# A change to a kernel

A Trainium2 kernel in Tile. Each change is traced through the code before it is run; then its result is given, and at the end why.

## The inputs

From the reference program:

~~~python
D_MODEL = 1024
BATCH = 1
SEQ = 2048
DEPTH = 1
D_MIX = D_MODEL
D_MLSTM = D_MIX // 2
D_POOL = D_MIX - D_MLSTM
N_MLSTM_HEADS = 4
HEAD_DIM = D_MLSTM // N_MLSTM_HEADS
POOL_WINDOWS = (2, 4, 8, 16)
N_POOL_GROUPS = len(POOL_WINDOWS)
POOL_GROUP_DIM = D_POOL // N_POOL_GROUPS
N_DIRS = 2
N_GATE_COLS = N_DIRS * 2 * N_MLSTM_HEADS
D_IN_PROJ = 4 * D_MLSTM + N_GATE_COLS + D_POOL
D_FF = 4 * D_MODEL
CHUNK = 128
EPS = 1e-6
kernel_name = "hybrid_mlstm_pool_adaln_encoder"
_drawn_inputs = setup_inputs
def setup_inputs(seed: int = 0) -> dict:
    key = jax.random.key(seed)
    ks = jax.random.split(key, 17)
    f32 = jnp.float32
    H = N_MLSTM_HEADS
    def nrm(k, shape, scale):
        return jax.random.normal(k, shape, f32) * scale
    x = nrm(ks[0], (BATCH, SEQ, D_MODEL), 1.0)
    c = nrm(ks[1], (BATCH, D_MODEL), 1.0)
    w_ada = nrm(ks[2], (DEPTH, D_MODEL, 6 * D_MODEL), D_MODEL ** -0.5)
    b_ada = nrm(ks[3], (DEPTH, 6 * D_MODEL), 0.02)
    g_mix = 1.0 + nrm(ks[4], (DEPTH, D_MODEL), 0.05)
    w_in = nrm(ks[5], (DEPTH, D_MODEL, D_IN_PROJ), D_MODEL ** -0.5)
    b_igate = nrm(ks[6], (DEPTH, N_DIRS, H), 0.1)
    b_fgate = (jnp.broadcast_to(jnp.linspace(3.0, 6.0, H, dtype=f32), (DEPTH, N_DIRS, H))
               + nrm(ks[7], (DEPTH, N_DIRS, H), 0.1))
    g_head = 1.0 + nrm(ks[8], (DEPTH, D_MLSTM), 0.05)
    w_pool = nrm(ks[9], (DEPTH, N_POOL_GROUPS, POOL_GROUP_DIM, POOL_GROUP_DIM), POOL_GROUP_DIM ** -0.5)
    pool_scale = 1.0 + nrm(ks[10], (DEPTH, D_POOL), 0.1)
    w_out = nrm(ks[11], (DEPTH, D_MIX, D_MODEL), D_MIX ** -0.5)
    g_ffn = 1.0 + nrm(ks[12], (DEPTH, D_MODEL), 0.05)
    w_ff1 = nrm(ks[13], (DEPTH, D_MODEL, D_FF), D_MODEL ** -0.5)
    w_ff2 = nrm(ks[14], (DEPTH, D_FF, D_MODEL), D_FF ** -0.5)
    g_final = 1.0 + nrm(ks[15], (D_MODEL,), 0.05)
    return {"x": x, "c": c, "w_ada": w_ada, "b_ada": b_ada, "g_mix": g_mix, "w_in": w_in,
            "b_igate": b_igate, "b_fgate": b_fgate, "g_head": g_head, "w_pool": w_pool,
            "pool_scale": pool_scale, "w_out": w_out, "g_ffn": g_ffn, "w_ff1": w_ff1,
            "w_ff2": w_ff2, "g_final": g_final}
def setup_inputs(seed=0):
    import zlib
    import numpy as np
    out = dict(_drawn_inputs(seed))
    spreads = {}
    factors = {'b_igate': 8.0, 'g_head': 5.602}
    for name, (base, spread) in spreads.items():
        noise = np.random.default_rng([zlib.crc32(name.encode()), seed]).standard_normal(out[name].shape)
        drawn = base * np.exp(spread * noise) if base else spread * noise
        out[name] = __import__('jax').numpy.asarray(drawn.astype(out[name].dtype))
    for name, factor in factors.items():
        out[name] = (out[name] * factor).astype(out[name].dtype)
    return out
~~~

## The kernel

This version passes the check below.

~~~python
from contextlib import ExitStack
import concourse.bass as bass
import concourse.tile as tile
from concourse import mybir
from concourse.masks import make_identity
from concourse._compat import with_exitstack
F32 = mybir.dt.float32
F32R = mybir.dt.float32r
BF16 = mybir.dt.bfloat16
AF = mybir.ActivationFunctionType
ALU = mybir.AluOpType
PSUM = bass.MemoryType.PSUM
DRAM = bass.MemoryType.DRAM
P = 128
D = 1024
T = 2048
KT = D // P
NT = T // P
NB = T // 512
H = 4
DFF = 4096
NF = DFF // P
EPS = 1e-6
WIN = (2, 4, 8, 16)
NEG = -1.0e30
FILL_NUM, FILL_DEN = 1, 2
VG = 272
@with_exitstack
def block_kernel(ctx, tc, x, x_t, cb, w_ada, b_ada, g_mix, g_ffn, g_head, p_scale, w_col, w_vg,
                 w_v2, w_o, w_1, w_2, w_pool, b_gate, edge, g_fin, out):
    nc = tc.nc
    ve, sc, gp, pe, dma = nc.vector, nc.scalar, nc.gpsimd, nc.tensor, nc.sync.dma_start
    def asf(ap):
        return ap.bitcast(F32)
    const = ctx.enter_context(tc.tile_pool(name="const", bufs=1))
    big = ctx.enter_context(tc.tile_pool(name="big", bufs=8))
    wp = ctx.enter_context(tc.tile_pool(name="wp", bufs=2))
    dram = ctx.enter_context(tc.tile_pool(name="dram", bufs=1, space=DRAM))
    psA = ctx.enter_context(tc.tile_pool(name="psA", bufs=2, space=PSUM))
    def raw(name, n=D):
        t = wp.tile([P, D], F32, tag="raw", name=name, bufs=3)
        return t[:, :n]
    def evt(name):
        return wp.tile([P, 516], F32, tag="ev", name=name, bufs=3)
    def mm(name):
        return psA.tile([P, 512], F32, tag="mm", name=name)
    def tp(name):
        return psA.tile([P, 512], F32, tag="tp", name=name)
    ident = const.tile([P, P], F32, name="ident")
    make_identity(nc, ident)
    ones = const.tile([P, P], F32, name="ones")
    gp.memset(ones, 1.0)
    mhalf = const.tile([P, NT], F32, name="mhalf")
    gp.memset(mhalf, -0.5)
    def small(name, src, n):
        t = const.tile([P, n], F32, name=name)
        dma(t, src)
        return t
    c_bc = wp.tile([P, D], F32, tag="bc", name="c_bc", bufs=1)
    c_row = raw("c_row")[0:1]
    dma(c_row, cb)
    bada = small("bada", b_ada, 48)
    gmix = small("gmix", g_mix, KT)
    mod = const.tile([P, 48], F32, name="mod")
    s1 = const.tile([P, KT], F32, name="s1")
    s2 = const.tile([P, KT], F32, name="s2")
    G2 = const.tile([P, 2, P], F32, name="G2")
    rstd2 = const.tile([P, NT], F32, name="rstd2")
    def late_consts():
        return (small("gffn", g_ffn, KT), small("ghead", g_head, H), small("pscale", p_scale, 4),
                small("bgate", b_gate, 2), small("edgec", edge, 64))
    qT_d = [[dram.tile([P, 512], F32, name=f"qTd{h}_{b}") for b in range(NB)] for h in range(H)]
    kT_d = [[dram.tile([P, 512], F32, name=f"kTd{h}_{b}") for b in range(NB)] for h in range(H)]
    kw_d = [[dram.tile([P, 4, P], F32, name=f"kwd{h}_{b}") for b in range(NB)] for h in range(H)]
    v_d = [dram.tile([H, P, 4, 129], F32, name=f"vd{b}") for b in range(NB)]
    o_d = [dram.tile([P, H, 512], F32, name=f"od{b}") for b in range(NB)]
    hm_d = [dram.tile([P, H, 512], F32, name=f"hmd{b}") for b in range(NB)]
    yb_d = [dram.tile([P, 4, 512], F32, name=f"ybd{b}") for b in range(NB)]
    u_d = dram.tile([P, P], F32, name="ud")
    a_d = dram.tile([P, P], F32, name="ad")
    mod_d = dram.tile([48, P], F32, name="modd")
    wo_d = [dram.tile([P, D], F32, name=f"wod{g}") for g in range(4)]
    x1_d = [dram.tile([P, D], F32, name=f"x1d{i}") for i in range(NT)]
    def mod_col(j, w=None):
        if w is None:
            w = raw(f"ada{j}")
        dma(w, w_ada[j])
        ve.scalar_tensor_tensor(w, w, 1.0, c_bc, ALU.mult, ALU.mult, accum_out=mod[:, j:j + 1])
        ve.tensor_tensor(mod[:, j:j + 1], mod[:, j:j + 1], bada[:, j:j + 1], ALU.add)
    def rstd_of(dst, ss, n, name):
        m = dst.shape[1]
        gp.tensor_scalar(dst, ss, 1.0 / n, EPS, ALU.mult, ALU.add)
        gp.tensor_tensor(dst, dst, mhalf[:, :m], ALU.pow)
    Hh, Hl = [None] * NB, [None] * NB
    with tc.tile_pool(name="pv", bufs=1) as pv, tc.tile_pool(name="psV", bufs=2, space=PSUM) as psV:
        sgc = pv.tile([P, D], F32, tag="xt", name="sgc", bufs=4)
        for n in range(2):
            q = slice(512 * n, 512 * n + 512)
            ps = tp(f"c{n}")
            pe.matmul(ps, ones[0:1, :], c_row[:, q], start=True, stop=True)
            sc.activation(sgc[:, q], ps, AF.Sigmoid)
            ve.tensor_tensor(c_bc[:, q], ps, sgc[:, q], ALU.mult)
        def stats(i, t):
            ss = pv.tile([P, 1], F32, tag="ss", name=f"ss{i}", bufs=4)
            junk = evt(f"jk{i}").bitcast(BF16)
            sc.activation(junk[:, :D], t, AF.Square, accum_out=ss)
            rstd_of(ss, ss, D, f"r{i}")
            return ss
        def h_tiles(b):
            Hh[b] = big.tile([P, KT, 512], F32R, tag="big", name=f"Hh{b}")
            Hl[b] = big.tile([P, KT, 512], F32R, tag="big", name=f"Hl{b}")
        def first_block():
            ts = []
            for i in range(4):
                t = pv.tile([P, D], F32, tag="xt", name=f"xt{i}", bufs=4)
                dma(t, x[i * P:(i + 1) * P, :])
                ts.append(t)
            for i in range(4):
                ve.tensor_scalar(ts[i], ts[i], stats(i, ts[i]), None, ALU.mult)
            h_tiles(0)
            return ts
        def later_block(b):
            dg = evt(f"dg{b}")[:, :512].rearrange("p (j n) -> p j n", j=4)
            for j in range(4):
                i = 4 * b + j
                t = raw(f"xs{i}")
                dma(t, x[i * P:(i + 1) * P, :])
                ve.tensor_scalar(dg[:, j], ident, stats(i, t), None, ALU.mult)
            h_tiles(b)
            xk = []
            for q in range(4):
                t = pv.tile([P, 2, 512], F32, tag="xt", name=f"xk{b}_{q}", bufs=4)
                dma(t, x_t[b, 2 * q:2 * q + 2].rearrange("a p n -> p a n"))
                xk += [t[:, 0], t[:, 1]]
            return dg, xk
        def rms_rows(b, dg):
            ps = tp(f"rb{b}")
            for j in range(4):
                pe.matmul(ps[:, j * P:(j + 1) * P], ones, dg[:, j], start=True, stop=True)
            return ps
        def split_k(b, k, src):
            hf = pv.tile([P, 512], F32, tag="hf", name=f"hf{b}_{k}", bufs=2)
            sc.activation(hf, src, AF.Identity, bias=mod[:, k:k + 1], scale=s1[:, k:k + 1])
            sc.copy(Hh[b][:, k, :], hf)
            ve.tensor_tensor(Hl[b][:, k, :], hf, asf(Hh[b][:, k, :]), ALU.subtract)
        def norm_first(ts, k):
            ps = tp(f"xT{k}")
            for j in range(4):
                pe.transpose(ps[:, j * P:(j + 1) * P], ts[j][:, k * P:(k + 1) * P], ident)
            split_k(0, k, ps)
        def norm_later(b, rb, xk, k):
            ve.tensor_tensor(xk[k], xk[k], rb, ALU.mult)
            split_k(b, k, xk[k])
        vgh, vgl, v2h, v2l = [], [], [], []
        def vg_weights():
            for p2 in range(KT // 2):
                r = raw(f"vg{p2}", 2 * VG).rearrange("p (a n) -> p a n", a=2)
                dma(r, w_vg[:, 2 * p2:2 * p2 + 2, :])
                hh = pv.tile([P, 2, VG], F32R, name=f"vgh{p2}")
                hl = pv.tile([P, 2, VG], F32R, name=f"vgl{p2}")
                sc.copy(hh, r)
                ve.tensor_tensor(hl, r, asf(hh), ALU.subtract)
                vgh.extend((hh[:, 0], hh[:, 1]))
                vgl.extend((hl[:, 0], hl[:, 1]))
            for p4 in range(KT // 4):
                r = raw(f"v2{p4}").rearrange("p (a n) -> p a n", a=4)
                dma(r, w_v2[:, 4 * p4:4 * p4 + 4, :])
                hh = wp.tile([P, 4, 256], F32R, tag="whi", name=f"v2h{p4}")
                hl = wp.tile([P, 4, 256], F32R, tag="wlo", name=f"v2l{p4}")
                sc.copy(hh, r)
                gp.tensor_tensor(hl, r, asf(hh), ALU.subtract)
                v2h.extend(hh[:, a] for a in range(4))
                v2l.extend(hl[:, a] for a in range(4))
        vacc = {}
        def vg_mm(i, k):
            b, j = divmod(i, 4)
            if k == 0 and i == 2:
                vacc[i] = (mm(f"vgp{i}"), mm(f"v2p{i}"))
            elif k == 0:
                vacc[i] = (psV.tile([P, 512], F32, tag="vg", name=f"vgp{i}"),
                           psV.tile([P, 512], F32, tag="v2", name=f"v2p{i}"))
            pa, pb = vacc[i]
            hh, hl = Hh[b][:, k, j * P:(j + 1) * P], Hl[b][:, k, j * P:(j + 1) * P]
            st, en = k == 0, k == KT - 1
            pe.matmul(pa[:, :VG], hh, vgh[k], start=st, stop=False)
            pe.matmul(pb[:, :256], hh, v2h[k], start=st, stop=False)
            pe.matmul(pa[:, :VG], hh, vgl[k], start=False, stop=False)
            pe.matmul(pb[:, :256], hh, v2l[k], start=False, stop=False)
            pe.matmul(pa[:, :VG], hl, vgh[k], start=False, stop=en)
            pe.matmul(pb[:, :256], hl, v2h[k], start=False, stop=en)
        def vg_out(i):
            b, j = divmod(i, 4)
            pa, pb = vacc.pop(i)
            g = G2.rearrange("p w (d h c) -> p d w h c", d=2, h=H)[:, :, :, :, i]
            ve.tensor_copy(g, pa[:, 0:16].rearrange("p (d w h) -> p d w h", d=2, w=2))
            vt = evt(f"vt{i}").rearrange("p (h e) -> p h e", h=H)
            sc.copy(vt[:, 0:2, 0:P], pa[:, 16:VG].rearrange("p (h e) -> p h e", h=2))
            ve.tensor_copy(vt[:, 2:4, 0:P], pb[:, 0:256].rearrange("p (h e) -> p h e", h=2))
            gp.memset(vt[:, :, P:P + 1], 1.0)
            dma(v_d[b][:, :, j, :].rearrange("h p e -> p h e"), vt)
        for k in range(KT):
            if k % 2 == 0:
                ada = big.tile([P, 4, D], F32, tag="big", name=f"ada_{k}")
            mod_col(8 + k, ada[:, 2 * (k % 2)])
            mod_col(k, ada[:, 2 * (k % 2) + 1])
            if k == 0:
                ts = first_block()
            if k == 1:
                vg_weights()
                gffn, ghead, pscale, bgate, edgec = late_consts()
            ve.scalar_tensor_tensor(s1[:, k:k + 1], mod[:, 8 + k:9 + k], 1.0, gmix[:, k:k + 1],
                                    ALU.add, ALU.mult)
            norm_first(ts, k)
        for b in range(NB):
            if b + 1 < NB:
                dg, xk = later_block(b + 1)
            for j in range(4):
                for k in range(KT):
                    vg_mm(4 * b + j, k)
                    if j == 0 and k == 5 and b + 1 < NB:
                        rb = rms_rows(b + 1, dg)
                        for q in range(KT):
                            norm_later(b + 1, rb, xk, q)
                vg_out(4 * b + j)
    gstack = ExitStack()
    gc = gstack.enter_context(tc.tile_pool(name="gc", bufs=1))
    vcol = gc.tile([P, P], F32, name="vcol")
    wkcol = gc.tile([P, P], F32, name="wkcol")
    emcol = gc.tile([P, P], F32, name="emcol")
    decb = gc.tile([P, P], F32, name="decb")
    def gate_rows(pg):
        def gt(name, n=P):
            return pg.tile([P, n], F32, name=name)
        li, lf, b_, m_, t0 = gt("g_li"), gt("g_lf"), gt("g_b"), gt("g_m"), gt("g_t")
        ps = tp("gT")
        pe.transpose(ps[:, 0:P], G2[:, 0], ident)
        pe.transpose(ps[:, P:2 * P], G2[:, 1], ident)
        ve.tensor_scalar(li, ps[:, 0:P], bgate[:, 0:1], None, ALU.add)
        ve.tensor_scalar(lf, ps[:, P:2 * P], bgate[:, 1:2], None, ALU.add)
        sc.activation(t0, lf, AF.Abs)
        sc.activation(t0, t0, AF.Exp, scale=-1.0)
        sc.activation(t0, t0, AF.Ln, bias=1.0)
        ve.scalar_tensor_tensor(lf, lf, 0.0, t0, ALU.min, ALU.subtract)
        fw, bw = slice(0, 64), slice(64, 128)
        ve.tensor_tensor_scan(b_[fw], ones[fw], lf[fw], 0.0, ALU.mult, ALU.add)
        ve.tensor_tensor_scan(b_[bw, ::-1], ones[bw], lf[bw, ::-1], 0.0, ALU.mult, ALU.add)
        ve.tensor_tensor_scan(m_[fw], lf[fw], li[fw], NEG, ALU.add, ALU.max)
        ve.tensor_tensor_scan(m_[bw, ::-1], lf[bw, ::-1], li[bw, ::-1], NEG, ALU.add, ALU.max)
        lasts = gt("g_last", 2)
        ve.tensor_copy(lasts[fw, 0:1], b_[fw, P - 1:P])
        ve.tensor_copy(lasts[bw, 0:1], b_[bw, 0:1])
        ve.tensor_copy(lasts[fw, 1:2], m_[fw, P - 1:P])
        ve.tensor_copy(lasts[bw, 1:2], m_[bw, 0:1])
        yield
        ps = tp("gL")
        pe.transpose(ps[0:1, 0:P], lasts[:, 0:1], ident)
        pe.transpose(ps[0:1, P:2 * P], lasts[:, 1:2], ident)
        rows = pg.tile([1, 4, P], F32, name="g_rows")
        ve.tensor_copy(rows[:, 0:2, :], ps[0:1, 0:2 * P].rearrange("p (a n) -> p a n", a=2))
        gp.memset(rows[:, 3, :], 0.0)
        for h in range(H):
            r = slice(h * NT, (h + 1) * NT)
            ve.tensor_tensor_scan(rows[:, 2, r], rows[:, 0, r], rows[:, 1, r], 0.0, ALU.add, ALU.max)
            r = slice(64 + h * NT, 64 + (h + 1) * NT)
            ve.tensor_tensor_scan(rows[:, 2, r][:, ::-1], rows[:, 0, r][:, ::-1],
                                  rows[:, 1, r][:, ::-1], 0.0, ALU.add, ALU.max)
        r2 = rows[:, 2, :].rearrange("p (d h c) -> p d h c", d=2, h=H)
        r3 = rows[:, 3, :].rearrange("p (d h c) -> p d h c", d=2, h=H)
        ve.tensor_copy(r3[:, 0, :, 1:NT], r2[:, 0, :, 0:NT - 1])
        ve.tensor_copy(r3[:, 1, :, 0:NT - 1], r2[:, 1, :, 1:NT])
        yield
        ps = tp("gM")
        pe.transpose(ps[:, 0:1], rows[:, 3, :], ident[0:1, 0:1])
        mp = gt("g_mp", 1)
        ve.tensor_copy(mp, ps[:, 0:1])
        ve.scalar_tensor_tensor(m_, b_, mp, m_, ALU.add, ALU.max)
        u = lf
        v = li
        ve.tensor_tensor(v, li, b_, ALU.subtract)
        ve.tensor_tensor(u, b_, m_, ALU.subtract)
        dma(u_d, u)
        ul = gt("g_ul", 1)
        ve.tensor_copy(ul[fw], u[fw, P - 1:P])
        ve.tensor_copy(ul[bw], u[bw, 0:1])
        a = t0
        sc.activation(a, u, AF.Exp, bias=mp)
        dma(a_d, a)
        wk = b_
        sc.activation(wk, v, AF.Exp, bias=ul)
        sc.activation(m_, m_, AF.Exp, scale=-1.0)
        ve.tensor_copy(ul[fw], a[fw, P - 1:P])
        ve.tensor_copy(ul[bw], a[bw, 0:1])
        dg = lf
        yield
        ps = tp("gC")
        pe.transpose(ps[:, 0:P], v, ident)
        pe.transpose(ps[:, P:2 * P], wk, ident)
        pe.transpose(ps[:, 2 * P:3 * P], m_, ident)
        ve.tensor_copy(vcol, ps[:, 0:P])
        ve.tensor_copy(wkcol, ps[:, P:2 * P])
        ve.tensor_copy(emcol, ps[:, 2 * P:3 * P])
        dd = gt("g_dd")
        ve.tensor_scalar(dd, ident, ul, None, ALU.mult)
        yield
        ps = tp("gD")
        pe.matmul(ps[:, 0:P], ones, dd, start=True, stop=True)
        ve.tensor_copy(decb, ps[:, 0:P])
    def col_weights(ci):
        r = raw(f"wr{ci}").rearrange("p (k n) -> p k n", k=KT)
        dma(r, w_col[ci])
        hh = wp.tile([P, KT, P], F32R, tag="whi", name=f"wh{ci}")
        hl = wp.tile([P, KT, P], F32R, tag="wlo", name=f"wl{ci}")
        sc.copy(hh, r)
        ve.tensor_tensor(hl, r, asf(hh), ALU.subtract)
        return hh, hl
    def col_mm(ci, b, w):
        hh, hl = w
        ps = mm(f"c{ci}_{b}")
        for k in range(KT):
            pe.matmul(ps, hh[:, k], Hh[b][:, k], start=k == 0, stop=False)
            pe.matmul(ps, hh[:, k], Hl[b][:, k], start=False, stop=False)
            pe.matmul(ps, hl[:, k], Hh[b][:, k], start=False, stop=k == KT - 1)
            if k in (2, 5, 7):
                yield
        return ps
    def drain(g):
        while True:
            try:
                next(g)
            except StopIteration as e:
                return e.value
    W0 = {}
    def wq0():
        W0["q"] = col_weights(0)
    def mod_row(j0):
        return mod_d[j0:j0 + KT, :].rearrange("(o a) n -> o (a n)", o=1).broadcast_to([P, D])
    with tc.tile_pool(name="pu", bufs=2) as pu, tc.tile_pool(name="psU", bufs=2, space=PSUM) as psU:
        wpl = pu.tile([P, 4, P], F32, name="wpl", bufs=1)
        dma(wpl, w_pool)
        pgs = ExitStack()
        pg = pgs.enter_context(tc.tile_pool(name="pg", bufs=1))
        gates = gate_rows(pg)
        w = col_weights(12)
        for g in range(4):
            win = WIN[g]
            hw = win // 2
            u = pu.tile([P, T + 16], F32, tag="u", name=f"u{g}")
            gp.memset(u[:, 0:8], 0.0)
            gp.memset(u[:, T + 8:T + 16], 0.0)
            for b in range(NB):
                cg = col_mm(12 + g, b, w)
                while True:
                    try:
                        next(cg)
                    except StopIteration as e:
                        ps = e.value
                        break
                if b or g:
                    next(gates, None)
                sc.copy(u[:, 8 + 512 * b:8 + 512 * b + 512], ps)
            w = col_weights(13 + g) if g < 3 else wq0()
            s = pu.tile([P, T + 16], F32, tag="s", name=f"s{g}", bufs=1)
            n = T + 15
            ve.tensor_tensor(s[:, 0:n], u[:, 0:n], u[:, 1:n + 1], ALU.add)
            d = 2
            while d < win:
                n -= d
                ve.tensor_tensor(s[:, 0:n], s[:, 0:n], s[:, d:n + d], ALU.add)
                d *= 2
            s = s[:, 8 - hw:8 - hw + T]
            ve.tensor_tensor(s[:, 0:8], s[:, 0:8], edgec[:, 16 * g:16 * g + 8], ALU.mult)
            ve.tensor_tensor(s[:, T - 8:T], s[:, T - 8:T], edgec[:, 16 * g + 8:16 * g + 16], ALU.mult)
            ve.scalar_tensor_tensor(s, s, 1.0 / win, u[:, 8:8 + T], ALU.mult, ALU.subtract)
            for b in range(NB):
                dma(yb_d[b][:, g, :], s[:, 512 * b:512 * b + 512])
            wr = raw(f"wor{g}")
            dma(wr, w_o[4 + g])
            ve.tensor_scalar(wr, wr, pscale[:, g:g + 1], None, ALU.mult)
            for n in range(2):
                ps = psU.tile([P, 512], F32, tag="y", name=f"wof{g}_{n}")
                pe.matmul(ps, wpl[:, g], wr[:, 512 * n:512 * n + 512], start=True, stop=True)
                e = evt(f"woe{g}_{n}")[:, :512]
                sc.copy(e, ps)
                dma(wo_d[g][:, 512 * n:512 * n + 512], e)
            for j in range(8 * g, 8 * g + 8):
                mod_col(16 + j)
        pgs.close()
        for k in range(KT):
            ve.scalar_tensor_tensor(s2[:, k:k + 1], mod[:, 32 + k:33 + k], 1.0, gffn[:, k:k + 1],
                                    ALU.add, ALU.mult)
    with tc.tile_pool(name="ps_", bufs=2) as sp, tc.tile_pool(name="psS", bufs=1, space=PSUM) as psS:
        def q_proj(h):
            w = W0.pop("q") if h == 0 else col_weights(h)
            for b in range(NB):
                ps = yield from col_mm(h, b, w)
                e = evt(f"q{h}_{b}")[:, :512]
                sc.mul(e, ps, float(P) ** -0.5)
                dma(qT_d[h][b], e)
        def k_proj(h, C):
            w = col_weights(4 + h)
            def post(b, ps):
                vt = sp.tile([P, 4, 129], F32, tag="va", name=f"va{h}_{b}", bufs=2)
                dma(vt, v_d[b][h])
                e = evt(f"k{h}_{b}")[:, :512]
                sc.copy(e, ps)
                dma(kT_d[h][b], e)
                yield
                pt = tp(f"kn{h}_{b}")
                for j in range(4):
                    pe.transpose(pt[:, j * P:(j + 1) * P], e[:, j * P:(j + 1) * P], ident)
                pt = pt.rearrange("p (c e) -> p c e", c=4)
                r0 = h * NT + 4 * b
                kf = evt(f"kf{h}_{b}")[:, :512].rearrange("p (c e) -> p c e", c=4)
                kb = sp.tile([P, 4, P], F32, tag="kb", name=f"kb{h}_{b}", bufs=1)
                r1 = r0 + 64
                ve.tensor_tensor(kb, pt, wkcol[:, r1:r1 + 4].unsqueeze(2).broadcast_to([P, 4, P]), ALU.mult)
                ve.tensor_tensor(kf, pt, wkcol[:, r0:r0 + 4].unsqueeze(2).broadcast_to([P, 4, P]), ALU.mult)
                dma(kw_d[h][b], kf)
                yield
                for j0 in (3, 1):
                    kv = psS.tile([P, 2, 256], F32, tag="kv", name=f"kvb{h}_{4 * b + j0}")
                    for j in (j0, j0 - 1):
                        c = 4 * b + j
                        if c == 0:
                            break
                        kvj = kv[:, j0 - j, 0:129]
                        pe.matmul(kvj, kb[:, j], vt[:, j], start=True, stop=True)
                        Cn = sp.tile([P, 129], F32, tag="Cb", name=f"Cb{h}_{c}", bufs=17)
                        if c == NT - 1:
                            ve.tensor_copy(Cn, kvj)
                        else:
                            ve.scalar_tensor_tensor(Cn, C[c], decb[:, r1 + j:r1 + j + 1], kvj,
                                                    ALU.mult, ALU.add)
                        C[c - 1] = Cn
                    yield
            p = iter(())
            for b in range(NB - 1, -1, -1):
                g = col_mm(4 + h, b, w)
                while True:
                    try:
                        next(g)
                    except StopIteration as e:
                        ps = e.value
                        break
                    next(p, None)
                    yield
                for _ in p:
                    pass
                p = post(b, ps)
                next(p)
            for _ in p:
                yield
        def scan(h, Cb):
            X = {}
            def s0(c):
                b, j = divmod(c, 4)
                if c % 2 == 0:
                    sl = slice(j * P, (j + 2) * P)
                    q2 = sp.tile([P, 2, P], F32, tag="q2", name=f"q2{h}_{c}")
                    dma(q2.rearrange("p a n -> p (a n)"), qT_d[h][b][:, sl])
                    k2 = sp.tile([P, 2, P], F32, tag="k2", name=f"k2{h}_{c}")
                    dma(k2.rearrange("p a n -> p (a n)"), kT_d[h][b][:, sl])
                    w2 = sp.tile([P, 2, P], F32, tag="w2", name=f"w2{h}_{c}")
                    dma(w2, kw_d[h][b][:, j:j + 2, :])
                    v2 = sp.tile([P, 2, 129], F32, tag="v2", name=f"v2{h}_{c}")
                    dma(v2, v_d[b][h, :, j:j + 2, :])
                    for a in range(2):
                        X[c + a] = dict(q=q2[:, a], k=k2[:, a], w=w2[:, a], v=v2[:, a])
                W = sp.tile([P, 2, P], F32, tag="W", name=f"W{h}_{c}", bufs=4)
                A = sp.tile([P, 2, P], F32, tag="A", name=f"A{h}_{c}", bufs=4)
                r0 = h * NT + c
                dma(W, u_d.rearrange("(d r) n -> r d n", d=2)[r0:r0 + 1].broadcast_to([P, 2, P]))
                dma(A, a_d.rearrange("(d r) n -> r d n", d=2)[r0:r0 + 1].broadcast_to([P, 2, P]))
                X[c].update(W=W, A=A)
            def s1(c):
                x_ = X[c]
                W, A = x_["W"], x_["A"]
                r0 = h * NT + c
                gp.affine_select(W[:, 0], W[:, 0], pattern=[[1, P]], compare_op=ALU.is_ge, fill=NEG,
                                 base=0, channel_multiplier=-1)
                gp.affine_select(W[:, 1], W[:, 1], pattern=[[-1, P]], compare_op=ALU.is_ge, fill=NEG,
                                 base=0, channel_multiplier=1)
                sc.activation(W[:, 0], W[:, 0], AF.Exp, bias=vcol[:, r0:r0 + 1])
                sc.activation(W[:, 1], W[:, 1], AF.Exp, bias=vcol[:, 64 + r0:65 + r0])
                S = psS.tile([P, 512], F32, tag="S", name=f"S{h}_{c}")
                pe.matmul(S[:, 0:P], x_["k"], x_["q"], start=True, stop=True)
                ve.tensor_tensor(W, W, S[:, 0:P].unsqueeze(1).broadcast_to([P, 2, P]), ALU.mult)
                ve.tensor_tensor(A, A, x_["q"].unsqueeze(1).broadcast_to([P, 2, P]), ALU.mult)
            def s2(c):
                x_ = X[c]
                W, A, v = x_["W"], x_["A"], x_["v"]
                a = c % 2
                r0 = h * NT + c
                num = psS.tile([P, 2, 256], F32, tag="num", name=f"n{h}_{c}", bufs=2)
                Cf = X.get("C")
                pe.matmul(num[:, 0, 0:129], W[:, 0], v, start=True, stop=c == 0)
                if c > 0:
                    pe.matmul(num[:, 0, 0:129], A[:, 0], Cf, start=False, stop=True)
                pe.matmul(num[:, 1, 0:129], W[:, 1], v, start=True, stop=c == NT - 1)
                if c < NT - 1:
                    pe.matmul(num[:, 1, 0:129], A[:, 1], Cb[c], start=False, stop=True)
                    kv = psS.tile([P, 2, 256], F32, tag="kv", name=f"kvf{h}_{c}")[:, 0, 0:129]
                    pe.matmul(kv, x_["w"], v, start=True, stop=True)
                    Cn = sp.tile([P, 129], F32, tag="Cf", name=f"Cf{h}_{c}")
                    if c == 0:
                        ve.tensor_copy(Cn, kv)
                    else:
                        ve.scalar_tensor_tensor(Cn, Cf, decb[:, r0:r0 + 1], kv, ALU.mult, ALU.add)
                    X["C"] = Cn
                den = sp.tile([P, 2], F32, tag="den", name=f"den{h}_{c}")
                em = emcol.rearrange("p (d r) -> p d r", d=2)[:, :, r0:r0 + 1]
                ve.tensor_tensor(den.unsqueeze(2), num[:, :, P:P + 1], em, ALU.max)
                ve.scalar_tensor_tensor(den.unsqueeze(2), num[:, :, P:P + 1], -1.0, den.unsqueeze(2),
                                        ALU.mult, ALU.max)
                ve.reciprocal(den, den)
                if a == 0:
                    X["hm"] = sp.tile([P, 2, P], F32, tag="hm", name=f"hm{h}_{c}", bufs=2)
                    X["ss"] = sp.tile([P, 2], F32, tag="ss", name=f"hss{h}_{c}")
                hm, ss = X["hm"], X["ss"]
                ve.tensor_scalar(hm[:, a], num[:, 0, 0:P], den[:, 0:1], None, ALU.mult)
                ve.scalar_tensor_tensor(hm[:, a], num[:, 1, 0:P], den[:, 1:2], hm[:, a], ALU.mult, ALU.add)
                jk = sp.tile([P, P], BF16, tag="jk", name=f"jk{h}_{c}", bufs=1)
                sc.activation(jk, hm[:, a], AF.Square, accum_out=ss[:, a:a + 1])
                if a == 1:
                    rstd_of(ss, ss, P, f"hr{h}_{c}")
                    ve.tensor_tensor(hm, hm, ss.unsqueeze(2).broadcast_to([P, 2, P]), ALU.mult)
                    X[c]["hm"] = hm
            def s3(c):
                b, j = divmod(c, 4)
                hm = X[c]["hm"]
                pt = tp(f"hT{h}_{c}")
                pe.transpose(pt[:, 0:P], hm[:, 0], ident)
                pe.transpose(pt[:, P:2 * P], hm[:, 1], ident)
                if j == 1:
                    X["e"] = sp.tile([P, 512], F32, tag="hme", name=f"hme{h}_{b}", bufs=1)
                e = X["e"]
                sc.mul(e[:, (j - 1) * P:(j + 1) * P], pt[:, 0:2 * P], ghead[:, h:h + 1])
                if j == 3:
                    dma(hm_d[b][:, h, :], e)
            s0(0)
            s0(1)
            yield
            s1(0)
            for c in range(NT + 2):
                if c + 2 < NT:
                    s0(c + 2)
                if c + 1 < NT:
                    s1(c + 1)
                yield
                if c < NT:
                    s2(c)
                yield
                if 2 <= c and c % 2 == 1:
                    s3(c - 2)
                yield
        def o_proj(h):
            w = col_weights(8 + h)
            for b in range(NB):
                ps = yield from col_mm(8 + h, b, w)
                e = evt(f"o{h}_{b}")[:, :512]
                sc.copy(e, ps)
                dma(o_d[b][:, h, :], e)
        def chain(*gs):
            for g in gs:
                yield from g
        Cb = [None] * NT
        for _ in chain(q_proj(0), k_proj(0, Cb)):
            pass
        for h in range(H):
            Cn = [None] * NT
            if h + 1 < H:
                fill = chain(q_proj(h + 1), k_proj(h + 1, Cn))
            else:
                fill = chain(*(o_proj(i) for i in range(H)))
            n = 0
            for _ in scan(h, Cb):
                n += 1
                if n % FILL_DEN < FILL_NUM:
                    next(fill, None)
            if h + 1 == H:
                mt = tp("modT")
                pe.transpose(mt[0:48, 0:P], mod, ident)
                me = evt("modTe")
                sc.copy(me[0:48, 0:P], mt[0:48, 0:P])
                dma(mod_d, me[0:48, 0:P])
                gt1 = wp.tile([P, D], F32, tag="bc", name="gt1", bufs=1)
                dma(gt1, mod_row(16))
            for _ in fill:
                pass
            Cb = Cn
    gstack.close()
    def tile_T(src, i, dst_h, dst_l, j, pool):
        for q in range(2):
            pt = tp(f"h2T{i}_{q}")
            for r in range(4):
                k = 4 * q + r
                pe.transpose(pt[:, r * P:(r + 1) * P], src[:, k * P:(k + 1) * P], ident)
            hf = evt(f"h2f{i}_{q}")[:, :512]
            for r in range(4):
                k = 4 * q + r
                sc.activation(hf[:, r * P:(r + 1) * P], pt[:, r * P:(r + 1) * P], AF.Identity,
                              bias=mod[:, 24 + k:25 + k], scale=s2[:, k:k + 1])
            f3 = hf.rearrange("p (r n) -> p r n", r=4)
            hh = dst_h[:, 4 * q:4 * q + 4, j * P:(j + 1) * P]
            ve.tensor_copy(hh, f3)
            ve.tensor_tensor(dst_l[:, 4 * q:4 * q + 4, j * P:(j + 1) * P], f3, asf(hh), ALU.subtract)
    H2 = {}
    def h2_tiles(b):
        H2[b] = (big.tile([P, KT, 512], F32R, tag="big", name=f"H2h{b}"),
                 big.tile([P, KT, 512], F32R, tag="big", name=f"H2l{b}"))
    with tc.tile_pool(name="po", bufs=2) as po, tc.tile_pool(name="psO", bufs=4, space=PSUM) as psO:
        woh, wol = {}, {}
        for q in (1, 0):
            hh = big.tile([P, 4, D], F32R, tag="big", name=f"woh{q}")
            hl = big.tile([P, 4, D], F32R, tag="big", name=f"wol{q}")
            for r in range(4):
                w = raw(f"wo{q}_{r}")
                dma(w, w_o[r] if q == 0 else wo_d[r])
                sc.copy(hh[:, r], w)
                ve.tensor_tensor(hl[:, r], w, asf(hh[:, r]), ALU.subtract)
                woh[4 * q + r], wol[4 * q + r] = hh[:, r], hl[:, r]
        Y, XR = {}, {}
        def y_prep(i):
            b, j = divmod(i, 4)
            sl = slice(j * P, (j + 1) * P)
            yh = po.tile([P, KT, P], F32R, tag="yh", name=f"yh{i}")
            yl = po.tile([P, KT, P], F32R, tag="yl", name=f"yl{i}")
            yb = po.tile([P, 4, P], F32, tag="yb", name=f"yb{i}")
            dma(yb, yb_d[b][:, :, sl])
            sc.copy(yh[:, 4:8], yb)
            ve.tensor_tensor(yl[:, 4:8], yb, asf(yh[:, 4:8]), ALU.subtract)
            ob = po.tile([P, 4, P], F32, tag="ob", name=f"ob{i}")
            dma(ob, o_d[b][:, :, sl])
            sc.activation(ob, ob, AF.Sigmoid)
            hb = po.tile([P, 4, P], F32, tag="hb", name=f"hb{i}")
            dma(hb, hm_d[b][:, :, sl])
            ve.tensor_tensor(hb, hb, ob, ALU.mult)
            sc.copy(yh[:, 0:4], hb)
            ve.tensor_tensor(yl[:, 0:4], hb, asf(yh[:, 0:4]), ALU.subtract)
            Y[i] = yh, yl
        def out_mm(i):
            yh, yl = Y.pop(i)
            acc = [psO.tile([P, 512], F32, tag="o", name=f"op{i}_{n}") for n in range(2)]
            for q in range(KT):
                k = (q + 4) % KT
                st, en = q == 0, q == KT - 1
                for n in range(2):
                    pe.matmul(acc[n], yh[:, k], woh[k][:, n * 512:n * 512 + 512], start=st, stop=False)
                for n in range(2):
                    pe.matmul(acc[n], yh[:, k], wol[k][:, n * 512:n * 512 + 512], start=False, stop=False)
                for n in range(2):
                    pe.matmul(acc[n], yl[:, k], woh[k][:, n * 512:n * 512 + 512], start=False, stop=en)
            return acc
        def out_post(i, acc):
            xt = raw(f"xo{i}")
            dma(xt, x[i * P:(i + 1) * P, :])
            xr = po.tile([P, D], F32, tag="xr", name=f"xr{i}")
            for n in range(2):
                s_ = slice(n * 512, n * 512 + 512)
                ve.tensor_tensor(xr[:, s_], acc[n], gt1[:, s_], ALU.mult)
            ve.tensor_tensor(xt, xt, xr, ALU.add)
            dma(x1_d[i], xt)
            sc.activation(xr, xt, AF.Square, accum_out=rstd2[:, i:i + 1])
            rstd_of(rstd2[:, i:i + 1], rstd2[:, i:i + 1], D, f"r2{i}")
            if i < 8:
                ve.tensor_scalar(xr, xt, rstd2[:, i:i + 1], None, ALU.mult)
            XR[i] = xr
        y_prep(0)
        y_prep(1)
        for i in range(NT):
            acc = out_mm(i)
            out_post(i, acc)
            if i + 2 < NT:
                y_prep(i + 2)
            if 1 <= i <= 8:
                b, j = divmod(i - 1, 4)
                if j == 0:
                    h2_tiles(b)
                tile_T(XR[i - 1], i - 1, H2[b][0], H2[b][1], j, po)
    gfin = wp.tile([P, D], F32, tag="bc", name="gfin", bufs=1)
    dma(gfin, g_fin.broadcast_to([P, D]))
    with tc.tile_pool(name="pf", bufs=1) as pf, tc.tile_pool(name="psF", bufs=4, space=PSUM) as psF:
        gt2 = pf.tile([P, D], F32, name="gt2")
        dma(gt2, mod_row(40))
        def ff_weights(src, f, nm, pool, fold):
            r = raw(f"{nm}r{f}")
            dma(r, src[f])
            if fold:
                gp.tensor_tensor(r, r, gt2, ALU.mult)
            hh = pool.tile([P, D], F32R, tag="whi", name=f"{nm}h{f}", bufs=2)
            hl = pool.tile([P, D], F32R, tag="wlo", name=f"{nm}l{f}", bufs=2)
            sc.copy(hh, r)
            ve.tensor_tensor(hl, r, asf(hh), ALU.subtract)
            return hh, hl
        def h2_late(i):
            b, j = divmod(i, 4)
            if j == 0:
                h2_tiles(b)
            xr = raw(f"x1r{i}")
            dma(xr, x1_d[i])
            ve.tensor_scalar(xr, xr, rstd2[:, i:i + 1], None, ALU.mult)
            tile_T(xr, i, H2[b][0], H2[b][1], j, pf)
        def final(t, dst, parts=1):
            ss = pf.tile([P, 2], F32, tag="ss", name=f"fss{t}", bufs=2)
            junk = evt(f"fj{t}").bitcast(BF16)
            n = D // parts
            for p in range(parts):
                sc.activation(junk[:, :n], dst[:, p * n:p * n + n], AF.Square, accum_out=ss[:, p:p + 1])
            if parts == 2:
                ve.tensor_tensor(ss[:, 0:1], ss[:, 0:1], ss[:, 1:2], ALU.add)
            rstd_of(ss[:, 0:1], ss[:, 0:1], D, f"fr{t}")
            for p in range(parts):
                q = slice(p * n, p * n + n)
                ve.scalar_tensor_tensor(dst[:, q], dst[:, q], ss[:, 0:1], gfin[:, q], ALU.mult, ALU.mult)
                dma(out[t * P:(t + 1) * P, q], dst[:, q])
        todo = []
        NC = NF // 2
        for sb in range(2):
            acc = [big.tile([P, 4, D], F32, tag="big", name=f"acc{sb}_{n}") for n in range(2)]
            for i in range(8):
                dma(acc[i // 4][:, i % 4], x1_d[8 * sb + i])
            for fc in range(NC):
                ah, al = {}, {}
                w1 = [ff_weights(w_1, 2 * fc + e, f"a{sb}_", wp, False) for e in range(2)]
                w2 = [ff_weights(w_2, 2 * fc + e, f"b{sb}_", pf, True) for e in range(2)]
                for b in range(2):
                    hh, hl = H2[2 * sb + b]
                    for e in range(2):
                        wh, wl = (w.rearrange("p (k n) -> p k n", k=KT) for w in w1[e])
                        ps = mm(f"f{sb}_{fc}_{b}{e}")
                        for k in range(KT):
                            pe.matmul(ps, wh[:, k], hh[:, k], start=k == 0, stop=False)
                            pe.matmul(ps, wh[:, k], hl[:, k], start=False, stop=False)
                            pe.matmul(ps, wl[:, k], hh[:, k], start=False, stop=k == KT - 1)
                        t = evt(f"t{sb}_{fc}_{b}{e}")[:, :512]
                        sc.activation(t, ps, AF.Relu)
                        ve.scalar_tensor_tensor(t, ps, 0.0, t, ALU.max, ALU.mult)
                        ah[b, e] = pf.tile([P, 512], F32R, tag=f"ah{b}{e}", name=f"ah{sb}_{fc}_{b}{e}")
                        al[b, e] = pf.tile([P, 512], F32R, tag=f"al{b}{e}", name=f"al{sb}_{fc}_{b}{e}")
                        sc.copy(ah[b, e], t)
                        ve.tensor_tensor(al[b, e], t, asf(ah[b, e]), ALU.subtract)
                if sb == 0 and 2 <= fc < 6:
                    h2_late(6 + fc)
                for i in range(8):
                    b, j = divmod(i, 4)
                    sl = slice(j * P, (j + 1) * P)
                    ps = [psF.tile([P, 512], F32, tag="f2", name=f"g{sb}_{fc}_{i}{n}") for n in range(2)]
                    last = sb == 1 and fc == NC - 1 and i == 7
                    for ns in ((0,), (1,)) if last else ((0, 1),):
                        for e in range(2):
                            wh, wl = w2[e]
                            st, en = e == 0, e == 1
                            for n in ns:
                                pe.matmul(ps[n], ah[b, e][:, sl], wh[:, n * 512:n * 512 + 512], start=st, stop=False)
                            for n in ns:
                                pe.matmul(ps[n], ah[b, e][:, sl], wl[:, n * 512:n * 512 + 512], start=False, stop=False)
                            for n in ns:
                                pe.matmul(ps[n], al[b, e][:, sl], wh[:, n * 512:n * 512 + 512], start=False, stop=en)
                    dst = acc[b][:, j]
                    for n in range(2):
                        s_ = slice(n * 512, n * 512 + 512)
                        ve.tensor_tensor(dst[:, s_], ps[n], dst[:, s_], ALU.add)
                    if fc == NC - 1 and sb == 0:
                        if i % 2 == 0:
                            h2_late(12 + i // 2)
                        todo.append((i, dst))
                    elif fc == NC - 1:
                        final(8 + i, dst, 2 if last else 1)
                    elif todo and i % 4 == 3:
                        final(*todo.pop(0))
_OUT = (T, D)
def _layout(a):
    import numpy as np
    def cols(v):
        return np.ascontiguousarray(v.reshape(-1, P).T)
    w_in = a["w_in"][0].reshape(KT, P, 2576).transpose(1, 0, 2)
    order = list(range(0, 1024, P)) + list(range(1536, 2048, P)) + list(range(2064, 2576, P))
    edge = np.ones((4, 16), np.float32)
    for g, w in enumerate(WIN):
        h = w // 2
        for t in range(h):
            edge[g, t] = w / (t + h)
        for t in range(8):
            cnt = min(8 - t, h) + h
            edge[g, 8 + t] = w / cnt
    bg = np.stack([np.repeat(a["b_igate"][0].reshape(-1), NT),
                   np.repeat(a["b_fgate"][0].reshape(-1), NT)], axis=1)
    d = {
        "x": a["x"][0],
        "x_t": a["x"][0].T.reshape(KT, P, NB, 512).transpose(2, 0, 1, 3),
        "cb": a["c"],
        "w_ada": a["w_ada"][0].T.reshape(48, P, D),
        "b_ada": cols(a["b_ada"][0]),
        "g_mix": cols(a["g_mix"][0]),
        "g_ffn": cols(a["g_ffn"][0]),
        "g_head": cols(a["g_head"][0]),
        "p_scale": cols(a["pool_scale"][0]),
        "w_col": np.stack([w_in[:, :, o:o + P] for o in order]),
        "w_vg": np.concatenate([w_in[:, :, 2048:2064], w_in[:, :, 1024:1280]], axis=2),
        "w_v2": w_in[:, :, 1280:1536],
        "w_o": a["w_out"][0].reshape(KT, P, D),
        "w_1": a["w_ff1"][0].reshape(KT, P, NF, P).transpose(2, 1, 0, 3).reshape(NF, P, D),
        "w_2": a["w_ff2"][0].reshape(NF, P, D),
        "w_pool": a["w_pool"][0].transpose(2, 0, 1),
        "b_gate": bg,
        "edge": np.broadcast_to(edge.reshape(1, 64), (P, 64)),
        "g_fin": a["g_final"].reshape(1, D),
    }
    return {k: np.ascontiguousarray(v, dtype=v.dtype) for k, v in d.items()}
def kernel(**inputs):
    import numpy as np
    import concourse.bacc as bacc
    from concourse.bass_utils import run_bass_kernel_spmd
    nc = bacc.Bacc("TRN2", target_bir_lowering=False, num_devices=1)
    arrays, args = {}, []
    for name, v in _layout({k: np.asarray(v) for k, v in inputs.items()}).items():
        arrays[f"in_{name}"] = v
        args.append(nc.dram_tensor(f"in_{name}", v.shape, mybir.dt.from_np(v.dtype),
                                   kind="ExternalInput").ap())
    args.append(nc.dram_tensor("out_0_dram", _OUT, F32, kind="ExternalOutput").ap())
    with tile.TileContext(nc) as tc:
        block_kernel(tc, *args)
    r = run_bass_kernel_spmd(nc, [arrays], core_ids=[0])
    return r.results[0]["out_0_dram"].reshape(1, T, D)
~~~

## The check

Each version is built for the chip and then run in the instruction-level simulator with its race detector on. The run must end, and the outputs must be finite and agree with the reference within bounds. A version can fail by a data race, a semaphore race, a deadlock, NaN or inf, wrong values, a read of memory that it has not written, or a refusal by the build. The simulator fills memory that was never written with NaN and refuses most reads of bytes that still belong to an earlier tile. Tile gives a tile its slot at its first write; tiles of one tag take their slots in the order in which the code first writes them, while other ready work may be reordered; a deadlock over slots is found when the kernel is built.

## Change 1, to the kernel above

~~~diff
--- before.py
+++ after.py
@@ -50,7 +50,7 @@
     make_identity(nc, ident)
     ones = const.tile([P, P], F32, name="ones")
     gp.memset(ones, 1.0)
-    mhalf = const.tile([P, NT], F32, name="mhalf")
+    mhalf = const.tile([P, 4], F32, name="mhalf")
     gp.memset(mhalf, -0.5)
     def small(name, src, n):
         t = const.tile([P, n], F32, name=name)
@@ -68,7 +68,7 @@
     rstd2 = const.tile([P, NT], F32, name="rstd2")
     def late_consts():
         return (small("gffn", g_ffn, KT), small("ghead", g_head, H), small("pscale", p_scale, 4),
-                small("bgate", b_gate, 2), small("edgec", edge, 64))
+                small("bgate", b_gate, 2))
     qT_d = [[dram.tile([P, 512], F32, name=f"qTd{h}_{b}") for b in range(NB)] for h in range(H)]
     kT_d = [[dram.tile([P, 512], F32, name=f"kTd{h}_{b}") for b in range(NB)] for h in range(H)]
     kw_d = [[dram.tile([P, 4, P], F32, name=f"kwd{h}_{b}") for b in range(NB)] for h in range(H)]
@@ -101,7 +101,7 @@
             sc.activation(sgc[:, q], ps, AF.Sigmoid)
             ve.tensor_tensor(c_bc[:, q], ps, sgc[:, q], ALU.mult)
         def stats(i, t):
-            ss = pv.tile([P, 1], F32, tag="ss", name=f"ss{i}", bufs=4)
+            ss = rstd2[:, i:i + 1]
             junk = evt(f"jk{i}").bitcast(BF16)
             sc.activation(junk[:, :D], t, AF.Square, accum_out=ss)
             rstd_of(ss, ss, D, f"r{i}")
@@ -176,6 +176,8 @@
             b, j = divmod(i, 4)
             if k == 0 and i == 2:
                 vacc[i] = (mm(f"vgp{i}"), mm(f"v2p{i}"))
+            elif k == 0 and i == 3:
+                vacc[i] = (tp(f"vgp{i}"), psV.tile([P, 512], F32, tag="v2", name=f"v2p{i}"))
             elif k == 0:
                 vacc[i] = (psV.tile([P, 512], F32, tag="vg", name=f"vgp{i}"),
                            psV.tile([P, 512], F32, tag="v2", name=f"v2p{i}"))
@@ -207,7 +209,7 @@
                 ts = first_block()
             if k == 1:
                 vg_weights()
-                gffn, ghead, pscale, bgate, edgec = late_consts()
+                gffn, ghead, pscale, bgate = late_consts()
             ve.scalar_tensor_tensor(s1[:, k:k + 1], mod[:, 8 + k:9 + k], 1.0, gmix[:, k:k + 1],
                                     ALU.add, ALU.mult)
             norm_first(ts, k)
@@ -330,13 +332,15 @@
             except StopIteration as e:
                 return e.value
     W0 = {}
-    def wq0():
-        W0["q"] = col_weights(0)
+    def wk0():
+        W0["k"] = col_weights(4)
     def mod_row(j0):
         return mod_d[j0:j0 + KT, :].rearrange("(o a) n -> o (a n)", o=1).broadcast_to([P, D])
     with tc.tile_pool(name="pu", bufs=2) as pu, tc.tile_pool(name="psU", bufs=2, space=PSUM) as psU:
         wpl = pu.tile([P, 4, P], F32, name="wpl", bufs=1)
         dma(wpl, w_pool)
+        edgec = pu.tile([P, 64], F32, name="edgec", bufs=1)
+        dma(edgec, edge)
         pgs = ExitStack()
         pg = pgs.enter_context(tc.tile_pool(name="pg", bufs=1))
         gates = gate_rows(pg)
@@ -358,7 +362,7 @@
                 if b or g:
                     next(gates, None)
                 sc.copy(u[:, 8 + 512 * b:8 + 512 * b + 512], ps)
-            w = col_weights(13 + g) if g < 3 else wq0()
+            w = col_weights(13 + g) if g < 3 else wk0()
             s = pu.tile([P, T + 16], F32, tag="s", name=f"s{g}", bufs=1)
             n = T + 15
             ve.tensor_tensor(s[:, 0:n], u[:, 0:n], u[:, 1:n + 1], ALU.add)
@@ -389,16 +393,8 @@
             ve.scalar_tensor_tensor(s2[:, k:k + 1], mod[:, 32 + k:33 + k], 1.0, gffn[:, k:k + 1],
                                     ALU.add, ALU.mult)
     with tc.tile_pool(name="ps_", bufs=2) as sp, tc.tile_pool(name="psS", bufs=1, space=PSUM) as psS:
-        def q_proj(h):
-            w = W0.pop("q") if h == 0 else col_weights(h)
-            for b in range(NB):
-                ps = yield from col_mm(h, b, w)
-                e = evt(f"q{h}_{b}")[:, :512]
-                sc.mul(e, ps, float(P) ** -0.5)
-                dma(qT_d[h][b], e)
-        def k_proj(h, C):
-            w = col_weights(4 + h)
-            def post(b, ps):
+        def qk_proj(h, C):
+            def k_post(b, ps):
                 vt = sp.tile([P, 4, 129], F32, tag="va", name=f"va{h}_{b}", bufs=2)
                 dma(vt, v_d[b][h])
                 e = evt(f"k{h}_{b}")[:, :512]
@@ -433,9 +429,16 @@
                                                     ALU.mult, ALU.add)
                         C[c - 1] = Cn
                     yield
+            def q_post(b, ps):
+                e = evt(f"q{h}_{b}")[:, :512]
+                sc.mul(e, ps, float(P) ** -0.5)
+                dma(qT_d[h][b], e)
             p = iter(())
-            for b in range(NB - 1, -1, -1):
-                g = col_mm(4 + h, b, w)
+            wk_ = W0.pop("k") if h == 0 else col_weights(4 + h)
+            wq_ = col_weights(h)
+            for n in range(2 * NB):
+                is_k, b = n < NB, (NB - 1 - n) % NB
+                g = col_mm(4 + h if is_k else h, b, wk_ if is_k else wq_)
                 while True:
                     try:
                         next(g)
@@ -446,10 +449,11 @@
                     yield
                 for _ in p:
                     pass
-                p = post(b, ps)
-                next(p)
-            for _ in p:
-                yield
+                if is_k:
+                    p = k_post(b, ps)
+                    next(p)
+                else:
+                    q_post(b, ps)
         def scan(h, Cb):
             X = {}
             def s0(c):
@@ -564,12 +568,12 @@
             for g in gs:
                 yield from g
         Cb = [None] * NT
-        for _ in chain(q_proj(0), k_proj(0, Cb)):
+        for _ in qk_proj(0, Cb):
             pass
         for h in range(H):
             Cn = [None] * NT
             if h + 1 < H:
-                fill = chain(q_proj(h + 1), k_proj(h + 1, Cn))
+                fill = qk_proj(h + 1, Cn)
             else:
                 fill = chain(*(o_proj(i) for i in range(H)))
             n = 0
@@ -757,6 +761,9 @@
                             for n in ns:
                                 pe.matmul(ps[n], al[b, e][:, sl], wh[:, n * 512:n * 512 + 512], start=False, stop=en)
                     dst = acc[b][:, j]
+                    urgent = ExitStack()
+                    if last:
+                        urgent.enter_context(tc.high_priority())
                     for n in range(2):
                         s_ = slice(n * 512, n * 512 + 512)
                         ve.tensor_tensor(dst[:, s_], ps[n], dst[:, s_], ALU.add)
@@ -768,6 +775,7 @@
                         final(8 + i, dst, 2 if last else 1)
                     elif todo and i % 4 == 3:
                         final(*todo.pop(0))
+                    urgent.close()
 _OUT = (T, D)
 def _layout(a):
     import numpy as np
~~~

### Trace

1. Hunks, in order.
 - `mhalf` shrinks from [P,16] to [P,4].
 - `late_consts` loses `edgec`, in both the definition and the unpack.
 - `stats` writes a column of `rstd2` instead of tag "ss".
 - `vg_mm` takes a "tp" slot for i == 3.
 - `wq0` becomes `wk0`, preloading `col_weights(4)`.
 - `edgec` becomes a [P,64] tile of pool `pu`.
 - `q_proj` and `k_proj` merge into `qk_proj`, with the four K blocks first and the four Q blocks after. Among the tags touched: whi, wlo, ev, va, kb, kv, Cb (17 slots).
 - The head-0 prologue and `fill` call `qk_proj`.
 - The last FFN group runs under `tc.high_priority()`.

2. `mhalf`: `rstd_of` reads `mhalf[:, :m]`. Its callers pass widths 1 (`ss` in `stats`, `rstd2[:, i:i+1]`, `ss[:, 0:1]`) and 2 (`rstd_of(ss, ss, P, ...)` in s2). The largest is 2, below 4. Closed.

3. `rstd2`: is a column of the first use still needed when `out_post` rewrites it? The readers are `ve.tensor_scalar(ts[i], ...)` and the `dg` writes, both in the first section. `out_post(i)` later writes the same column with `accum_out` before reading it. `mod` columns, never cleared, and recycled `ss` slots show that accum_out overwrites. Closed by `accum_out=rstd2[:, i:i + 1]`.

4. i == 3: "tp" has 2 slots. rb1 is first written at i=0, k=5 and read by `norm_later(1, ...)` straight after. vgp3 takes a slot at i=3 and `vg_out(3)` empties it; rb2 follows at i=4, k=5. The bank is 2 KiB and VG=272 fp32 fits. psA 4 banks plus psV 4 banks is 8. The "v2" order 0,1,3,4 is harmless. Closed.

5. `edgec`: `dma(edgec, edge)` precedes `edgec[:, 16 * g:...]`, and the indices reach 64. It lives inside `pu`, where all its reads are. Growth in `pu` is 256 B per partition and `const` loses as much. Closed.

6. Weights: whi/wlo have 2 slots. `col_weights(4)` follows the last pool matmuls of g=3, then `col_weights(0)` takes the slot of `col_weights(15)`. For h+1 both slots are free, since the previous head's projections are complete. Closed.

7. Block indices: n=0..3 gives (3-n)%4 = 3,2,1,0; n=4..7 gives (-1)%4=3, then 2,1,0. Every block of q and k is written, and `for _ in fill: pass` finishes before the next scan. At n=4 `for _ in p` completes `k_post(0)`. Values are covered.

8. Question: the K work now starts at the first fill call. Are there enough "Cb" slots while the scan still holds its own 15 (Cb[0..14])?
 The scan yields once, then three times per c: s2(c) is issued before yield 3c+3. Fill runs at even n, so call m is at n=2m, with floor(2m/3) s2 steps issued.
 `col_mm` yields 3 times per block. Calls 1-3 cover block b=3. Call 4 starts `k_post(3)` and advances it to its second yield. Call 5 runs `j0=3` (two Cn) and call 6 runs `j0=1` (two Cn). Block 2 does this at calls 8 and 9, block 1 at 11 and 12, block 0 at 14 and 15, with only one Cn at call 15.

9. Slot counts, old live + new:
 - call 5 (n=10): 3 done, 12+2=14.
 - call 6 (n=12): 4 done, 11+4=15.
 - call 8 (n=16): 5 done, 10+6=16.
 - call 9 (n=18): 6 done, 9+8=17.
 - call 11 (n=22): 7 done, 8+10=18.
 - call 12 (n=24): 8 done, 7+12=19.
 - call 14: 6+14=20; call 15: 5+15=20.
 The new tiles cannot retire, being the next head's `Cb[c]`. Before the change, Q spent 12 calls first, so K's first Cn came at call 17 (11 done, 4+2=6). The total never passed 15.

10. Exceeding 17 in code order is not yet a deadlock, since ready work may be scheduled ahead. Call 11 (c=7,6): the tenth new tile needs Cb[7] freed, by `pe.matmul(num[:, 1, 0:129], A[:, 1], Cb[c], ...)` of s2(7). Its Cf comes from s2(6), whose `kvf` precedes this kvb in code order. s2(7)'s num matmuls can therefore run, Cb[7] frees, and the tile is placed. This one resolves.

11. Call 12 (n=24, after s2(7), before s2(8)): the kvb tile for c=5,4 takes the single "kv" slot (`psS` bufs=1). Its first STT needs an eleventh new tile, so live must fall to 6. s2(8) uses the Cf made by s2(7), whose kvf(7) came before this kvb, so its num matmuls run and Cb[8] frees. C[4] is written.
 The second STT writes C[3], the twelfth new tile, so live must fall to 5 and Cb[9] must be freed. Both halves of kvb must be read before "kv" is free, so "kv" stays held.

12. Can Cb[9] be freed? s2(9) issues `pe.matmul(num[:, 0, 0:129], A[:, 0], Cf, ...)` before the matmul on Cb[9]. That Cf is written in s2(8) from `kvf{h}_8`, which needs the "kv" slot and comes after kvb in tag order. So it waits for C[3].
 Could the num[:, 1] matmuls overtake the stalled num[:, 0] one? Both halves share one 2 KiB bank (2×256 fp32) of one tile, and Tile keeps TensorE instructions in one bank in queue order. Overtaking would also be wrong: per the Trainium skill's PSUM page, a start matmul clears the written bits of the whole bank, so the open num[:, 0] group would lose its partial sum.
 The cycle: C[3] → Cb[9] release → s2(9) Cf matmul → Cf from kvf(8) → "kv" slot → kvb(5,4) fully read → C[3].

13. Other readers give no relief: the remaining old tiles Cb[10..14] retire only at still later s2 steps, and the new ones only in the next scan. Free slots are therefore exactly zero. The cycle arises in the scan of h=0, with fill for head 1.

14. The `urgent` stack is opened per i and closed by `urgent.close()`. It changes priority only and wraps the last group's additions and `final`. Data dependences remain. No fault found.

15. Weighing: steps 2-7 and 14 close. The one fault is the Cb/kv slot cycle of steps 11-12, met at build during slot allocation and not dependent on timing. It rests on 17 slots against a demand of 19, one "kv" slot, and kept order within num's bank. The forecast is a deadlock found when the kernel is built.

Verdict before the run: it deadlocks (chance of passing: 10 in 100).

### Result

The version deadlocked.

~~~text
DeadlockException: Deadlock detected!
Tile w20_12_3360 (needed by I-3361, InstDMACopy from kernel.py::468) is waiting for a slot of tag 'w2' of pool 'ps_' (bufs=2); all of that tag's slots are held by w20_10_3225, w20_8_3087.
Tile v20_12_3362 (needed by I-3363, InstDMACopy from kernel.py::470) is waiting for a slot of tag 'v2' of pool 'ps_' (bufs=2); all of that tag's slots are held by v20_10_3227, v20_8_3089.
Tile kvf0_8_3275 (needed by I-3276, InstMatmult from kernel.py::507) is waiting for a slot of tag 'kv' of pool 'psS' (bufs=1); all of that tag's slots are held by kvb1_5_3209.
Tile Cb1_4_3214 (needed by I-3215, InstTensorScalarPtr from kernel.py::428) is waiting for a slot of tag 'Cb' of pool 'ps_' (bufs=17); all of that tag's slots are held by Cb0_10_2457, Cb0_11_2454, Cb0_12_2416, Cb0_13_2413, Cb0_14_2403, Cb0_15_2400, Cb1_10_3027, Cb1_11_3024, Cb1_12_2938, Cb1_13_2935, Cb1_14_2889, Cb1_15_2886, Cb1_5_3211, Cb1_6_3165, Cb1_7_3162, Cb1_8_3076, Cb1_9_3073.
Tile W0_13_3421 (needed by I-3423, InstDMACopy from kernel.py::476) is waiting for a slot of tag 'W' of pool 'ps_' (bufs=4); all of that tag's slots are held by W0_10_3229, W0_11_3305, W0_12_3364, W0_9_3167.
Tile A0_13_3422 (needed by I-3424, InstDMACopy from kernel.py::477) is waiting for a slot of tag 'A' of pool 'ps_' (bufs=4); all of that tag's slots are held by A0_10_3230, A0_11_3306, A0_12_3365, A0_9_3168.
Tile va2_2_3972 (needed by I-3973, InstDMACopy from kernel.py::399) is waiting for a slot of tag 'va' of pool 'ps_' (bufs=2); all of that tag's slots are held by va1_0_3245, va2_3_3834.
Tile n0_11_3437 (needed by I-3438, InstMatmult from kernel.py::500) is waiting for a slot of tag 'num' of pool 'psS' (bufs=2); all of that tag's slots are held by n0_10_3393, n0_9_3321.
Tile k21_2_3697 (needed by I-3698, InstDMACopy from kernel.py::466) is waiting for a slot of tag 'k2' of pool 'ps_' (bufs=2); all of that tag's slots are held by k20_14_3470, k21_0_3669.
[cut]
~~~

## Trying a fix

Steps 11-12 found this: Cb1_4 lacks one of 17 'Cb' slots, held by six Cb0 tiles (10-15) and eleven Cb1 tiles (5-15); kvf0_8 waits behind kvb1_5 for 'kv'. The message is cut. `is_k, b = n < NB, ...` packs the K blocks; a repair must space them.

~~~diff
--- before.py
+++ after.py
@@ -438,5 +438,5 @@
             wq_ = col_weights(h)
             for n in range(2 * NB):
-                is_k, b = n < NB, (NB - 1 - n) % NB
+                is_k, b = n % 2 == 0, NB - 1 - n // 2
                 g = col_mm(4 + h if is_k else h, b, wk_ if is_k else wq_)
                 while True:
~~~

K and Q blocks alternate, K still first. New `Cb` tiles come at fill calls 5-6, 11-12, 17-18 and 23-24, so old plus new tiles number 14 then 15 each time, below 17. C stays in descending order, and Q0 covers the last `k_post`. Slots, pools and weights keep their sizes; both weight pairs were already held together. The cut message may hide another fault, perhaps in 'tp' or the high-priority tail, but none is visible. Chance of passing: 90 in 100.

The patched version passed the check.

The run confirms that alternating K and Q blocks removes the deadlock and that no further fault shows in the check, neither in 'tp' nor in the tail; the patched version was not run on a chip. It cures the fault: K blocks are spaced instead of packed. It gives up four K blocks in a row before the Q blocks, for head 0 too, where no scan is live. The word "must" in the try is too strong, for spacing is not the only repair: 20 "Cb" slots would meet the highest demand counted in step 9, if SBUF has room for them, and that was not run. A second "kv" slot would not fit, since `psA` and `psS` already fill all eight PSUM banks.

## Why change 1 failed

The rule is one of slots: 17 "Cb" and 1 "kv", granted in the order in which the code first writes the tiles. It comes from the code and the message. Before the change, the Q blocks ran first, so a later head's first new state came only at fill call 17, when the scan had freed most of its own. That order kept the total at or below 15.

On a chip. The build stops while the instructions are being ordered, so no program exists and nothing reaches a chip.

The trace in hindsight. The forecast was right, and for the right cause; steps 11 and 12 decided it and hold. Step 12 rested partly on TensorE order within num's bank. The message fits that, with `n0_9` unreleased, but does not name the matmul pair. The other hunks, closed in steps 2 to 5 and 14, and the weight order of step 6 stand in the patched version too, which passed; no run tested one of them alone. Of step 7, the patch replaces the block indices: `n % 2 == 0` and `NB - 1 - n // 2` still visit every block of K and Q once, K in descending order.

To carry over. When a change moves a producer of long-lived tiles earlier against the scan that frees the same tag, count old plus new live tiles at each fill call. Then check whether the next release depends on anything that can only follow the stalled producer, here the single "kv" slot that it holds.
